# A change to a kernel

A Trainium2 kernel in raw Bass. Each change is traced through the code before it is run; then its result is given, and at the end why.

## The inputs

From the reference program:

~~~python
D_MODEL = 1024
BATCH = 1
SEQ = 512
DEPTH = 1
N_META = 16
GRID_W = 64
Q_BLOCK = 128
HEAD_DIM = 64
ROPE_THETA = 10000.0
EPS = 1e-6
A_HEADS = 8
A_KV_HEADS = 2
A_GROUP = A_HEADS // A_KV_HEADS
A_WIDTH = A_HEADS * HEAD_DIM
A_KV_WIDTH = A_KV_HEADS * HEAD_DIM
B_HEADS = 4
B_VDIM = 2 * HEAD_DIM
B_WIDTH = B_HEADS * B_VDIM
MIX_WIDTH = A_WIDTH + B_WIDTH
IN_WIDTH = A_WIDTH + 2 * A_KV_WIDTH + 3 * B_WIDTH
D_FF = -(-8 * D_MODEL // (3 * 256)) * 256
MLA_HEADS = 8
MLA_Q_RANK = 384
MLA_KV_RANK = 256
MLA_NOPE_DIM = 64
MLA_ROPE_DIM = 32
MLA_V_DIM = 64
MLA_QK_DIM = MLA_NOPE_DIM + MLA_ROPE_DIM
FOX_HEADS = 8
FOX_HEAD_DIM = 64
FOX_WIDTH = FOX_HEADS * FOX_HEAD_DIM
MIX_WIDTH_2 = MLA_HEADS * MLA_V_DIM + FOX_WIDTH
BLOCK_Q = 128
IN_SPLITS = (MLA_Q_RANK, MLA_KV_RANK, MLA_ROPE_DIM, FOX_WIDTH, FOX_WIDTH, FOX_WIDTH, FOX_HEADS)
IN_WIDTH_2 = sum(IN_SPLITS)
PEER_HEADS = 8
N_KEYS = 128
N_EXPERTS = N_KEYS * N_KEYS
PEER_QDIM = 256
PEER_HALF = PEER_QDIM // 2
def setup_inputs(seed=0):
    out = dict(first_inputs(seed))
    for name, value in second_inputs(seed + 1).items():
        if name != "x":
            out[name + "_2"] = value
    return out
def setup_inputs(seed=0):
    import zlib
    import numpy as np
    out = dict(_drawn_inputs(seed))
    spreads = {}
    factors = {'a_q_norm_g': 8.0,
     'a_k_norm_g': 8.0,
     'b_lambda_k1': 8.0,
     'b_lambda_q2': 8.0,
     'b_ada_2': 7.54,
     'norm1_g_2': 8.0,
     'mla_qa_g_2': 8.0,
     'mla_kva_g_2': 8.0,
     'w_uq_2': 2.899,
     'mla_q_g_2': 8.0,
     'mla_k_g_2': 8.0,
     'fox_q_g_2': 8.0,
     'fox_k_g_2': 8.0,
     'norm2_g_2': 8.0}
    for name, (base, spread) in spreads.items():
        noise = np.random.default_rng([zlib.crc32(name.encode()), seed]).standard_normal(out[name].shape)
        drawn = base * np.exp(spread * noise) if base else spread * noise
        out[name] = __import__('jax').numpy.asarray(drawn.astype(out[name].dtype))
    for name, factor in factors.items():
        out[name] = (out[name] * factor).astype(out[name].dtype)
    return out
~~~

## The kernel

This version passes the check below. Parts that the changes do not touch are left out, as marked.

~~~python
from contextlib import ExitStack
import numpy as np
import concourse.bass as bass
from concourse import mybir
ALU = mybir.AluOpType
ACT = mybir.ActivationFunctionType
F32 = mybir.dt.float32
F32R = mybir.dt.float32r
I32 = mybir.dt.int32
U32 = mybir.dt.uint32
AX = mybir.AxisListType
P = 128
D = 1024
KD = D // P
T = 4
META = 16
KEYS = T * P + META
HALF = KEYS // 2
FF = 2816
NF = FF // P
EPS = 1e-6
HD = 64
SCALE = HD ** -0.5
LAM_INIT = 0.2
MLA_QK = 96
MLA_SCALE = MLA_QK ** -0.5
QR, KVR = 384, 256
LAT = 680
HEADS2 = 16
PH, TOPK, NKEYS = 8, 16, 128
SLOTS = PH * TOPK
DT = T - 1
DN = DT * P
# ... lines 34 to 41 stand in the diff
UR, VR, GB, RW = 3, 3, 4, 3
NCAND = 16 + 15 * 8
FIRST_ROW, LAST_ROW = 4, NE - AHEAD
LOW = -3.0e38
MASK = -(2.0 ** 100)
CH = 2048
W_IN, W_OUT = 0, 9
W_GU = W_OUT + 4
W_DOWN = W_GU + NF
W_IN2 = W_DOWN + NF // 2
W_LAT = W_IN2 + 9
W_O2 = W_LAT + 3
W_PQ = W_O2 + 4
NCHUNK = W_PQ + 8
WR = 6
C_G1, C_GF, C_N1, C_N2, C_BADA, C_QA, C_KVA, NCOL = 0, 8, 16, 24, 32, 80, 83, 85
K_ID, K_TRIU, K_MASK, K_ONES, K_IOTA, K_FREQ, NCONST = 0, 128, 256, 384, 512, 528, 544
RA_ROPE, RA_SUB, RA_LAM, NRA = 0, 512, 640, 896
RB_C, RB_MQ, RB_MK, RB_FQ, RB_FK, RB_BF, NRB = 0, 1024, 1120, 1216, 1280, 1344, 1352
TWO_PI = 2.0 * np.pi
PI2_A = 6.28125
# ... lines 63 to 66 left out
def build(nc, wst, wada, x_in, meta_in, cols_in, rowsa_in, rowsb_in, rope_in, const_in, pos_in,
          subk_in, peer_u, peer_v, out):
    ctx = ExitStack()
    with ctx:
        def sb(name, shape, dt=F32):
            return ctx.enter_context(nc.sbuf_tensor(name, shape, dt))
        def sem(name):
            return ctx.enter_context(nc.semaphore(name))
        def cut(arena, at, *dims):
            n = int(np.prod(dims))
            v = arena[:, at:at + n]
# ... lines 78 to 86 left out
        ps = ctx.enter_context(nc.psum_tensor("ps", [P, 8, 512], F32))
# ... lines 88 to 171 left out
        qktok = [[cut(r2, at, 8, MLA_QK), cut(r2, at + 768, 8, MLA_QK)] for at in (12960, 14496)]
# ... lines 173 to 198 left out
        keys = cut(r1, 10720, NKEYS)
# ... lines 200 to 215 left out
        gst = cut(r2, 16960, 2, T * PH)
        stage = [cut(big, NKEYS * HT * b, NKEYS, HT) for b in range(2)]
        one = [[cut(r1, CHUNK * P * (2 * b + a), CHUNK, P) for a in range(2)] for b in range(4)]
        slotT = [gates[:, 0, 0:384], gates[:, 0, 384:768], r1[:, 10240:10624]]
        xback = [cut(big, 8192 + D * i, D) for i in range(T)]
        hot = cut(r2, 0, 2, SLOTS, TOPK)
# ... lines 222 to 225 left out
        picks = [v.rearrange("p (a s) -> p a s", a=2) for v in (gates[:, 0, 768:1024], r1[:, 10848:11104], rowsb[:, 0:256])]
        gring = cut(big, 0, 2, 2 * DT, GB * HT)
# ... lines 228 to 247 left out
        u_by_key, v_by_key = (w.rearrange("(a b) d -> a b d", b=NKEYS) for w in (peer_u, peer_v))
        xd = nc.dram_tensor("xd", (T, P, D), F32).ap()
        gd = nc.dram_tensor("gd", (2 * DT, P, NKEYS * HT), F32).ap()
# ... lines 251 to 278 left out
        fc_acc = sem("fc_acc")
        la_rms, la_n, la_tr, la_T, la_acc, la_ev = (
            sem(n) for n in ("la_rms", "la_n", "la_tr", "la_T", "la_acc", "la_ev"))
        mq_red, mq_rms, mq_tok, mq_tr, mq_ev = (sem(n) for n in ("mq_red", "mq_rms", "mq_tok", "mq_tr", "mq_ev"))
        s2_ready, max2, exp2, pt2, pt2_done, av2, o2_done = (
            sem(n) for n in ("s2_ready", "max2", "exp2", "pt2", "pt2_done", "av2", "o2_done"))
        h2_tr, h2_ev, qp_acc, qp_ev, sk_acc, sk_ev = (
            sem(n) for n in ("h2_tr", "h2_ev", "qp_acc", "qp_ev", "sk_acc", "sk_ev"))
        hd_ready, top_done, gate_exp, picks_ready, slot_tr, slot_ready = (
            sem(n) for n in ("hd_ready", "top_done", "gate_exp", "picks_ready", "slot_tr", "slot_ready"))
        one_ready, g_acc, g_ev = (sem(n) for n in ("one_ready", "g_acc", "g_ev"))
        g_out = [[sem(f"g_out{b}{q}") for q in range(4)] for b in range(2)]
        g_in = [sem(f"g_in{i}") for i in range(2)]
        u_load = [sem(f"u_load{i}") for i in range(UR)]
        v_load = [sem(f"v_load{i}") for i in range(VR)]
        keys_acc, u_tr, u_hi_done, u_lo_done, v_hi_done, v_lo_done = (
            sem(n) for n in ("keys_acc", "u_tr", "u_hi_done", "u_lo_done", "v_hi_done", "v_lo_done"))
        a_acc, a_ready, w_done, ew_hi_done, ew_lo_done, v_acc = (
            sem(n) for n in ("a_acc", "a_ready", "w_done", "ew_hi_done", "ew_lo_done", "v_acc"))
        u_in = [sem(f"u_in{i}") for i in range(RW)]
        v_in = [sem(f"v_in{i}") for i in range(RW)]
# ... lines 300 to 306 stand in the diff
        ln_base = [0, 5, 9, 13]
        def chunk(eng, c):
            eng.wait_ge(w_load[c % WR], 16 * (c // WR + 1))
        def high_of(c):
            if c < W_GU:
                return (mid_hi if c < W_OUT + 2 else w2_hi)[:, (c - W_OUT) % 2, :]
            if c < W_LAT:
                return (w_hi if c < W_IN2 else w2_hi)[:, (c - W_GU) % 2, :]
            return (w2_hi if c < W_O2 + 2 else o2_hi)[:, (c - W_O2) % 2, :]
        def split_no(c):
            return c - W_OUT + 1 - (W_O2 - W_LAT if c >= W_O2 else 0)
        def passes(w_parts, h_parts):
            (whi, wlo), (hhi, hlo) = w_parts, h_parts
            return ((whi, hhi), (wlo, hhi), (whi, hlo))
        gate_at = (NF - 5, NF - 3)
        def rows_of(t):
            return P if t < T else META
        pv_jobs = []
        for t in range(T):
            for h in range(8):
                pv_jobs.append((t, 16 * t + h, 1, h))
            for h in range(4):
                pv_jobs.append((t, 16 * t + 8 + 2 * h, 2, h))
# ... lines 330 to 332 left out
        for d in range(SLOTS):
            rows3.append((0, d))
            if d >= 24:
                rows3.append((1, d - 24))
        rows3 += [(1, n) for n in range(SLOTS - 24, SLOTS)]
        def row_step(n):
            return FIRST_ROW + n * (LAST_ROW - FIRST_ROW) // len(rows3)
        def rows_at(i):
            return [n for n in range(len(rows3)) if row_step(n) == i]
        dots_step = [row_step(rows3.index((0, 16 * h + 15))) for h in range(PH)]
        head_step = [max(3 * h, row_step(rows3.index((0, 16 * h))) - 10) for h in range(PH)]
        def tops_at(i):
            return [(h, part) for h in range(PH) for part in range(3) if i == head_step[h] + part]
        def stage_free(eng, n):
            if n >= 2:
                for q in range(4):
                    eng.wait_ge(g_out[n % 2][q], 16 * (n // 2))
        def gates_out(eng, q):
            for b in range(2):
                eng.wait_ge(g_out[b][q], 16 * DT)
        def in_bank(s):
            return 3 if s % 2 and s < 2 * AHEAD else 1
        def acc_bank(j):
# ... lines 356 to 362 stand in the diff
        block = ctx.enter_context(nc.Block())
        @block.sync
        def _(sp):
            for t in range(T):
                sp.dma_start(x[:, t, :], x_in[t]).then_inc(x_in_s[t], 16)
            for c in range(WR):
                sp.dma_start(ring[:, c, :], wst[c]).then_inc(w_load[c], 16)
            whole = (NCHUNK - WR) // WR
            with sp.Fori(0, whole) as i:
                for c in range(WR):
                    sp.wait_ge(w_used, i * WR + (c + 1))
                    sp.dma_start(ring[:, c, :], wst[bass.ds(i * WR + (WR + c), 1), :, :].rearrange("a p n -> p (a n)")
                                 ).then_inc(w_load[c], 16)
            for c in range(WR * (whole + 1), NCHUNK):
                sp.wait_ge(w_used, c - WR + 1)
                sp.dma_start(ring[:, c % WR, :], wst[c]).then_inc(w_load[c % WR], 16)
            def load_u(j):
                if j >= UR:
                    sp.wait_ge(u_tr, 2 * (j - UR) + 2)
                sp.dma_start(uraw[:, j % UR, :], u_by_key[:, j, :]).then_inc(u_load[j % UR], 16)
# ... lines 383 to 401 left out
            sp.wait_ge(g_acc, DT * NCH)
# ... lines 403 to 423 left out
            sp.dma_start(out[DT], xback[DT]).then_inc(y_out, 16)
            for t in range(DT):
# ... lines 426 to 429 left out
        def _(pool):
            pool.memset(qz, 0.0).then_inc(setup_pool, 1)
            def split(c):
# ... lines 433 to 435 left out
                pool.tensor_tensor(w_lo[:, c % WR, :], ring[:, c % WR, :], high_of(c).bitcast(F32),
                                   ALU.subtract).then_inc(w_lo_done, 1)
# ... lines 438 to 440 left out
            pool.wait_ge(exp_done, 16 * (T - 1) + 8)
            split(W_OUT + 2)
            split(W_OUT + 3)
            pool.wait_ge(mixt_ev, T)
            for m in range(48):
                if m == 4:
                    pool.wait_ge(out_acc, 4 * T)
                    pool.dma_start(crow, rowsb_in[:, RB_C:RB_C + D].broadcast_to([P, D])).then_inc(crow_in_s, 16)
                if m >= 4:
                    pool.wait_ge(ada_used, m - 3)
                pool.dma_start(adar[:, m % 4, :], wada[m]).then_inc(ada_load[m % 4], 16)
            pool.wait_ge(gate_ev, 2)
            pool.wait_ge(ln_tr, 13)
            pool.memset(ftok, 0.0)
            pool.drain()
            pool.memset(ftok[:, 0:2, :, HD:HD + 1], 1.0)
            pool.memset(ftok[:, 2:4, :, HD + 1:HD + 2], 1.0)
            pool.drain().then_inc(setup_pool, 1)
            pool.wait_ge(exp2, HEADS2 * (T - 1) + 8)
            split(W_O2)
# ... lines 461 to 475 stand in the diff
                rows, got, done, table = ((urows, u_in, u_row, peer_u), (vrows, v_in, v_row, peer_v))[kind]
                if kind == 0 and n % TOPK == 0:
                    pool.wait_ge(idx_ready, n // TOPK + 1)
                if n >= RW:
                    pool.wait_ge(done, n - RW + 1)
                pool.indirect_dma_start(rows[n % RW], None, table, bass.IndirectOffsetOnAxis(ap=idx[:, n:n + 1], axis=0)
                                        ).then_inc(got[n % RW], 16)
        @block.scalar
        def _(act):
            act.dma_start(const[:], const_in).then_inc(const_in_s, 16)
            act.dma_start(cols[:], cols_in).then_inc(const_in_s, 16)
            act.dma_start(xmeta[0:META, :], meta_in).then_inc(x_in_s[4], 16)
            act.dma_start(ropec, rope_in).then_inc(rope_in_s, 16)
            act.dma_start(ropeg, rowsa_in[:, 0:512].broadcast_to([P, 512])).then_inc(rope_in_s, 16)
            act.dma_start(rowsa[:], rowsa_in[:, 512:NRA].broadcast_to([P, NRA - 512])).then_inc(rope_in_s, 16)
            act.dma_start(rowsb[:], rowsb_in[:, D:NRB].broadcast_to([P, NRB - D])).then_inc(rowsb_in_s, 16)
            act.dma_start(pos[:], pos_in).then_inc(rowsb_in_s, 16)
            def norm(layer, tiles, junk):
                for t in tiles:
                    o, n = ln_base[layer] + t, rows_of(t)
# ... lines 496 to 518 left out
            def pj_evac(j):
# ... lines 520 to 525 left out
                if n in (0, 1, 3, 4):
                    h = 4 * n if n < 2 else 8 + 4 * (n - 3)
                    act.activation(qz[0:64, h:h + 4:2, s:s + P], b[0:64], ACT.Copy)
                    act.activation(qz[64:P, h + 1:h + 4:2, s:s + P], b[64:P], ACT.Copy).then_inc(pj_ev, 1)
                elif n == 2:
                    act.activation(kTa[:, :, s:s + r], b[:, :, 0:r], ACT.Copy).then_inc(pj_ev, 1)
                else:
                    act.activation(kTb[:, 2 * (n - 5):2 * (n - 5) + 2, s:s + r], b[:, :, 0:r],
                                   ACT.Copy).then_inc(pj_ev, 1)
            for j, (n, t) in enumerate(pj_jobs):
# ... lines 536 to 538 left out
                if n < 7:
# ... lines 540 to 545 left out
                    if n == 2:
                        act.activation(va[0:r, t, :], b[:, P:256], ACT.Copy)
                    act.activation(raw[0:r, j % 3, 0:w], b[:, 0:w], ACT.Copy)
                else:
                    act.activation(vb[0:r, t, (n - 7) * 256:(n - 6) * 256], b, ACT.Copy)
# ... lines 551 to 557 left out
            def high_part(c):
# ... lines 559 to 561 left out
                act.activation(high_of(c), ring[:, c % WR, :], ACT.Copy).then_inc(w_hi_done, 1)
# ... lines 563 to 570 left out
            def prob_evac(p):
# ... lines 572 to 574 left out
                act.activation(probT[:, p % 2, 0:512], ps[:, 4 + p % 2, :], ACT.Copy).then_inc(pta_done, 1)
# ... lines 576 to 586 left out
            def mix_and_norm(first, layer, junk):
                for t in range(T + 1):
                    if t < T:
                        act.wait_ge(mixt_tr, first + t + 1)
                        act.activation(h_hi[:, :, t * P:(t + 1) * P],
                                       ps[:, 0:2, :].rearrange("p a (b n) -> p (a b) n", n=P),
                                       ACT.Copy).then_inc(mixt_ev, 1)
# ... lines 594 to 600 left out
            def high_act(g):
                if g >= 2:
                    act.wait_ge(w_used, W_DOWN + g - 1)
                act.activation(a_hi[:, g % 2], aT[:, 2 * g:2 * g + 2, :], ACT.Copy).then_inc(a_hi_done, 1)
# ... lines 605 to 608 left out
            for f in range(NF):
# ... lines 610 to 616 left out
                for g in range(2):
                    if f == gate_at[g] + 1:
                        act.wait_ge(gate_acc, g + 1)
                        act.activation(gates[:, g, :].rearrange("p (a b) -> p a b", a=2),
                                       ps[:, 4 + 2 * g:6 + 2 * g, :], ACT.Copy).then_inc(gate_ev, 1)
# ... lines 622 to 632 left out
            def fx_evac(k):
# ... lines 634 to 637 left out
                act.activation(dst[:, h:h + 4, t * P:(t + 1) * P],
                               ps[:, k % 4, :].rearrange("p (a n) -> p a n", a=4), ACT.Copy).then_inc(fx_ev, 1)
            def latent_squares(t):
                for i, (at, n) in enumerate(((0, QR), (QR, KVR))):
                    act.drain()
                    act.activation(lat_junk[:, 0:n], lat[:, t, at:at + n], ACT.Square, scale=n ** -0.5, bias=zero[:],
# ... lines 644 to 647 left out
            for j in range(9 * T):
# ... lines 649 to 654 left out
                if n < 3:
                    first = 256 * ((n + 2) % 3)
                    w = min(256, LAT - first)
                    act.activation(lat[:, t, first:first + w], b[:, 0:w], ACT.Copy)
                elif n < 7:
# ... lines 660 to 664 left out
                    act.activation(fraw[:, k % 2, :], b, ACT.Copy)
                else:
                    act.activation(v_fox[:, t, 256 * (n - 7):256 * (n - 6)], b, ACT.Copy)
# ... lines 668 to 683 left out
            act.activation(pair_r[:, 0, :], ident, ACT.Copy)
            act.activation(pair_r[:, 1, :], maskt, ACT.Copy)
            def latent_evac(t):
                for g in range(4):
                    dst = qT_mla if g < 2 else kT_mla
                    act.wait_ge(mq_tr, 4 * t + g + 1)
                    act.activation(dst[0:MLA_QK, 4 * (g % 2):4 * (g % 2) + 4, t * P:(t + 1) * P],
                                   ps[0:MLA_QK, 6 + g % 2, :].rearrange("p (a n) -> p a n", a=4),
                                   ACT.Copy).then_inc(mq_ev, 1)
            for t in range(T):
# ... lines 694 to 703 left out
                act.activation(qtok, ps[:, 2:4, 0:384].rearrange("p a (b n) -> p a b n", n=MLA_QK), ACT.Copy)
                kv = ps[:, 4:6, :].rearrange("p a (b n) -> p (a b) n", n=P)
                act.activation(ktok[:, :, 0:64], kv[:, :, 0:64], ACT.Copy)
                act.activation(v_mla[:, t, :].rearrange("p (h n) -> p h n", h=8), kv[:, :, 64:P], ACT.Copy)
                act.activation(ktok[:, :, 64:96], each(lat[:, t, 640:672], 8), ACT.Copy)
# ... lines 709 to 718 left out
            for i in range(T * HEADS2 + 1):
# ... lines 720 to 728 left out
                if i >= 1:
# ... lines 730 to 734 left out
                    act.activation(probT2[:, u % 2, 0:n], ps[:, 2 + u % 2, 0:n], ACT.Copy).then_inc(pt2_done, 1)
            mix_and_norm(T, 3, xn4)
            act.wait_ge(h2_tr, 1)
            act.activation(h2.rearrange("p (a b) -> p a b", a=2), ps[:, 4:6, :], ACT.Copy).then_inc(h2_ev, 1)
            def u_high(s):
# ... lines 740 to 742 left out
                act.activation(uT_hi[:, s % 2], ps[:, in_bank(s), :].rearrange("p (k n) -> p k n", k=KD // 2), ACT.Copy
                               ).then_inc(u_hi_done, 1)
            def v_high(i):
# ... lines 746 to 748 left out
                act.activation(v_hi[:, i % 2, :], vraw[:, i % VR, :], ACT.Copy).then_inc(v_hi_done, 1)
            def w_high(i):
# ... lines 751 to 753 left out
                act.activation(ew_hi[:, i % 2, :], w_of[:, i % 2, :], ACT.Copy).then_inc(ew_hi_done, 1)
# ... lines 755 to 760 left out
            def u_rest(s):
# ... lines 762 to 764 left out
                act.activation(uT_lo[:, s % 2], ps[:, in_bank(s), :].rearrange("p (k n) -> p k n", k=KD // 2), ACT.Copy
                               ).then_inc(u_lo_done, 1)
            for c in range(17):
                if c < 16:
                    act.wait_ge(qp_acc, c + 1)
                    if c >= 4:
                        act.wait_ge(sk_acc, c - 3)
                    act.activation(qpT[:, c % 4, :], ps[:, c % 4, :], ACT.Copy).then_inc(qp_ev, 1)
                if c >= 1:
                    act.wait_ge(sk_acc, c)
                    act.activation(scf[:, :, (c - 1) * P:c * P],
                                   ps[:, 4 + (c - 1) % 4, :].rearrange("p (t n) -> p t n", t=T),
                                   ACT.Copy).then_inc(sk_ev, 1)
            def slots_evac(t):
                act.wait_ge(slot_tr, t + 1)
                act.activation(slotT[t], ps[:, 2, 0:384], ACT.Copy).then_inc(slot_ready, 1)
            def half_evac(s):
                if s + 1 < 2 * AHEAD:
                    u_rest(s + 1)
                if s % 2 and s < 2 * AHEAD - 1:
                    gelu(s // 2)
# ... lines 786 to 792 stand in the diff
            act.wait_ge(x_out, 16 * T)
            u_high(0)
            u_high(1)
# ... lines 796 to 805 stand in the diff
                    h, at = n * CHUNK // HT, n * CHUNK % HT
# ... lines 807 to 814 stand in the diff
                        act.wait_ge(g_ev, n + 1)
                        for q in range(4):
                            act.dma_start(gd[h][:, 32 * HT * q:32 * HT * q + 32 * HT],
                                          stage[h % 2][:, 32 * q:32 * q + 32, :].rearrange("p e t -> p (e t)")).then_inc(g_out[h % 2][q], 16)
                    for s in halves_after(n):
                        half_evac(s)
            for s in range(2 * LAST, 2 * AHEAD):
                half_evac(s)
            w_high(0)
            v_high(0)
            def gate_exp3(h):
                act.wait_ge(top3, h + 1)
                g = gate[:, DT, TOPK * h:TOPK * h + TOPK]
                act.activation(g, g, ACT.Exp, bias=zero[:]).then_inc(gate3, 1)
            def gelu3(h):
                act.wait_ge(dots_done, h + 1)
                d = dots[:, TOPK * h:TOPK * h + TOPK]
                act.activation(d, d, ACT.Gelu_apprx_tanh, bias=zero[:]).then_inc(gelu_done, 1)
            for i in range(NE):
                s = 2 * (i + AHEAD)
                if i + AHEAD - 1 < NE:
# ... lines 836 to 843 left out
                for h in range(PH):
# ... lines 845 to 849 left out
        def _(v):
# ... lines 851 to 853 left out
            def norm(layer, tiles, buf):
# ... lines 855 to 862 left out
                def evac(t):
# ... lines 864 to 872 left out
                    if layer == 3:
# ... lines 874 to 876 left out
                        v.tensor_tensor(dst, dst, over(shift, n), ALU.add).then_inc(ln_hT, 1)
                        return
                    at = slice(t * P, t * P + n)
                    full, high, low = (h_full if layer == 1 else h2_full)[:, :, at], h_hi[:, :, at], (h_lo if layer == 1 else h2_lo)[:, :, at]
                    v.tensor_tensor(full, src, over(g, n), ALU.mult)
                    v.drain()
                    if layer == 2:
                        v.tensor_tensor(full, full, over(mod[:, 0:KD], n), ALU.add)
# ... lines 885 to 887 left out
                    v.tensor_tensor(low, full, high.bitcast(F32), ALU.subtract).then_inc(ln_hT, 1)
# ... lines 889 to 904 left out
            def pj_reduce(j):
# ... lines 906 to 908 left out
                v.tensor_reduce(qst[0:r, j % 4, 0, 0:hh],
                                sqb[0:r, j % 2, 0:64 * hh].rearrange("p (h d) -> p h d", h=hh), AX.X, ALU.add)
# ... lines 911 to 913 left out
            def pj_rope(j):
# ... lines 915 to 935 left out
                if n == 2:
                    dst = tok[0:r, j % 3, :].rearrange("p (h two d) -> p h two d", h=2, two=2)
                    rb3 = rb[0:r, 0:w].rearrange("p (h d) -> p h d", h=hh)
                    v.tensor_tensor(dst[:, :, 0, :], straight, rb3, ALU.add)
                    v.tensor_tensor(dst[:, :, 1, :], straight, rb3, ALU.add)
                    v.drain().then_inc(pj_tok, 1)
                else:
                    v.tensor_tensor(tok[0:r, j % 3, :], ra[0:r, :], rb[0:r, :], ALU.add).then_inc(pj_tok, 1)
# ... lines 944 to 953 left out
            v.tensor_reduce(neglam[:, 0:2], xr[:, 0:128].rearrange("p (a d) -> p a d", a=2), AX.X,
                            ALU.add).then_inc(once_dve, 1)
            v.wait_ge(once_act, LAM_EXP)
            v.tensor_tensor(neglam[:, 0:1], neglam[:, 3:4], neglam[:, 2:3], ALU.subtract)
            v.drain()
            v.tensor_scalar(neglam[:, 1:2], neglam[:, 0:1], LAM_INIT, None, ALU.subtract)
            v.drain()
            def low_part(c):
                v.wait_ge(w_hi_done, split_no(c))
                v.tensor_tensor(w_lo[:, c % WR, :], ring[:, c % WR, :], high_of(c).bitcast(F32),
                                ALU.subtract).then_inc(w_lo_done, 1)
            def mixed_low(first, t, low):
                v.wait_ge(mixt_ev, first + t + 1)
                at = slice(t * P, (t + 1) * P)
                v.tensor_tensor(low[:, :, at], ps[:, 0:2, :].rearrange("p a (b n) -> p (a b) n", n=P),
                                h_hi[:, :, at].bitcast(F32), ALU.subtract).then_inc(mixt_lo, 1)
            def score_max(s):
                v.wait_ge(s_ready, s + 1)
                v.tensor_reduce(sst[:, 0, s:s + 1], ps[:, 2 * (s % 2):2 * (s % 2) + 2, 0:HALF], AX.XY, ALU.max)
                v.drain()
                v.tensor_scalar(sst[:, 1, s:s + 1], sst[:, 0, s:s + 1], -SCALE, None, ALU.mult).then_inc(max_ready, 1)
            def finish_probs(i):
# ... lines 976 to 979 left out
                if n == 2:
# ... lines 981 to 984 left out
                    v.scalar_tensor_tensor(out=prob[:, s % 4, :], in0=prob[:, (s + 1) % 4, :], scalar=coef[:, c:c + 1],
                                           in1=prob[:, s % 4, :], op0=ALU.mult, op1=ALU.add)
# ... lines 987 to 992 left out
            def head_out(i):
# ... lines 994 to 1000 left out
                else:
                    at = 512 + P * h
                    v.tensor_scalar(mixed[:, t, at:at + P], ps[:, 6 + i % 2, o:o + P], sst[:, 3, s:s + 1], None,
# ... lines 1004 to 1015 left out
            for t in range(T):
# ... lines 1017 to 1020 left out
                v.tensor_reduce(ost[:, 0, 4 * t:4 * t + 4], sqo.rearrange("p (h d) -> p h d", h=4), AX.X,
                                ALU.add).then_inc(sub_sq, 1)
# ... lines 1023 to 1033 left out
            def low_act(g):
                v.wait_ge(a_hi_done, g + 1)
                v.tensor_tensor(a_lo[:, g % 2], aT[:, 2 * g:2 * g + 2, :], a_hi[:, g % 2].bitcast(F32),
                                ALU.subtract).then_inc(a_lo_done, 1)
            scaled, evac = norm(1, range(T), xn1)
            for t in range(T):
                if t + 1 < T:
                    mixed_low(0, t + 1, h_lo)
                for n in range(4):
                    v.wait_ge(out_acc, 4 * t + n + 1)
                    xs = x[:, t, 256 * n:256 * n + 256]
                    v.tensor_tensor(xs, xs, ps[:, 4 + n, 0:256], ALU.add).then_inc(out_add, 1)
# ... lines 1046 to 1052 left out
            v.tensor_scalar(ctmp, ctmp, 1.0, None, ALU.add)
# ... lines 1054 to 1058 left out
            def modulation(m):
                v.wait_ge(ada_load[m % 4], 16 * (m // 4 + 1))
                v.tensor_tensor_reduce(out=adar[:, m % 4, :], in0=adar[:, m % 4, :], in1=crow, scale=1.0, scalar=0.0,
                                       op0=ALU.mult, op1=ALU.add, accum_out=mod[:, m:m + 1])
                v.drain().then_inc(ada_used, 1)
            for f in range(NF):
# ... lines 1065 to 1071 left out
                if f == 16:
                    v.tensor_tensor(mod[:], mod[:], cols[:, C_BADA:C_BADA + 48], ALU.add)
                    v.drain()
                for g in range(2):
                    if f == gate_at[g] - 1:
                        scale = mod[:, 24 * g + KD:24 * g + 2 * KD]
                        gain = cols[:, C_N1 + KD * g:C_N1 + KD * g + KD]
                        v.scalar_tensor_tensor(out=gs[:, g, :], in0=scale, scalar=1.0, in1=gain, op0=ALU.add, op1=ALU.mult)
# ... lines 1080 to 1086 left out
            for t in range(T):
                for half in range(2):
                    v.wait_ge(down_acc, 2 * t + half + 1)
                    xs = x[:, t, 512 * half:512 * half + 512]
                    v.tensor_tensor(xs, xs, ps[:, 2 * t + half, :], ALU.add).then_inc(down_add, 1)
# ... lines 1092 to 1104 left out
            v.tensor_tensor(y.rearrange("p (t h) -> p t h", t=T), lat[:, :, 672:680],
                            each(rowsb[:, RB_BF - D:RB_BF - D + 8], T), ALU.add)
# ... lines 1107 to 1111 left out
            v.tensor_tensor(logf[:, 2, :], logf[:, 2, :], logf[:, 1, :], ALU.subtract).then_inc(once_dve, 1)
# ... lines 1113 to 1119 left out
            for q, quarter in ((2, 0.25), (3, 0.0)):
                red = trig[:, q, :]
                v.tensor_scalar(turn, ang, 1.0 / TWO_PI, quarter, ALU.mult, ALU.add)
                v.drain()
                v.tensor_scalar(turn, turn, ROUND, None, ALU.add)
                v.drain()
                v.tensor_scalar(turn, turn, ROUND, None, ALU.subtract)
                v.drain()
                src = ang
                for part in (PI2_A, PI2_B, PI2_C):
                    v.scalar_tensor_tensor(out=red, in0=turn, scalar=-part, in1=src, op0=ALU.mult, op1=ALU.add)
                    v.drain()
                    src = red
                if quarter:
                    v.tensor_scalar(red, red, float(np.pi / 2), None, ALU.add)
# ... lines 1135 to 1145 left out
            for k in range(17):
                if k < 16:
                    v.wait_ge(p2_ev, 3 * T + k + 1)
                    v.tensor_reduce(fst[:, 0, k, :], fsq.rearrange("p (h d) -> p h d", h=4), AX.X, ALU.add).then_inc(fx_red, 1)
# ... lines 1150 to 1153 left out
                if k >= 1:
# ... lines 1155 to 1170 left out
                    at = HD if isk else HD + 1
                    h = 4 * ((n - 3) % 2)
                    v.tensor_copy(buf[:, :, at], fcum[:, 1 if isk else 0, t, h:h + 4])
# ... lines 1174 to 1195 left out
            for t in range(T):
# ... lines 1197 to 1199 left out
                v.tensor_reduce(mst[:, 0, t, :].rearrange("p (a b) -> p a b", a=2), msq, AX.X, ALU.add).then_inc(mq_red, 1)
# ... lines 1201 to 1213 left out
                for i, buf in bufs:
# ... lines 1215 to 1220 left out
                    v.tensor_tensor(lo, rp[:, 0], rp[:, 1], ALU.subtract)
                    v.tensor_tensor(hi, rp[:, 2], rp[:, 3], ALU.add)
                    v.drain().then_inc(mq_tok, 1)
            for i in range(T * HEADS2 + 2):
                if i < T * HEADS2:
                    t, h = i // HEADS2, i % HEADS2
                    v.wait_ge(s2_ready, i + 1)
                    v.tensor_reduce(sst2[:, 0, i:i + 1], ps[:, i % 2, 0:(t + 1) * P], AX.X, ALU.max)
# ... lines 1229 to 1245 left out
            for t in range(T):
                if t + 1 < T:
                    mixed_low(T, t + 1, mid_lo)
                for n in range(4):
# ... lines 1250 to 1254 left out
                    v.tensor_tensor(xs, xs, tmp, ALU.add).then_inc(out_add, 1)
# ... lines 1256 to 1260 left out
            for t in range(DT):
# ... lines 1262 to 1264 left out
                v.tensor_tensor(hd_lo[:, :, t * P:t * P + P], full, hd_hi[:, :, t * P:t * P + P].bitcast(F32),
                                ALU.subtract).then_inc(hd_ready, 1)
            def key_tops(t, h):
                keep = topi[:, t, :].rearrange("p (a h k) -> p a h k", a=2, h=PH)[:, :, h, :]
                halves_in = [sc[:, (t * PH + h) * 256 + P * a:(t * PH + h) * 256 + P * a + P] for a in range(2)]
# ... lines 1270 to 1281 left out
            def pair_tops(t, h):
                c0, c1 = cand[:, 0, :], cand[:, 1, :]
                keep = besti[:, t, TOPK * h:TOPK * h + TOPK]
                v.tensor_scalar(c0[:, 0:16], topv[:, 1, :], topv[:, 0, 0:1], None, ALU.add)
                v.tensor_tensor(c0[:, 16:NCAND].rearrange("p (a b) -> p a b", a=15), over(topv[:, 0, 1:16], 8),
                                each(topv[:, 1, 0:8], 15), ALU.add)
# ... lines 1288 to 1291 left out
                v.match_replace(out=c1, in_to_replace=bestv[:, 0:8], in_values=c0, imm_value=LOW)
                v.drain()
                v.max(bestv[:, 8:16], c1)
                v.drain()
                v.max_index(keep[:, 8:16], bestv[:, 8:16], c1)
                return v.tensor_scalar(gate[:, t, TOPK * h:TOPK * h + TOPK], bestv, bestv[:, 0:1], None, ALU.subtract)
            def pair_ranks(pairs, raw, both, carry):
                v.tensor_scalar(raw[:, 0, :], pairs, 3, None, ALU.logical_shift_right)
                v.tensor_scalar(raw[:, 1, :], pairs, 7, None, ALU.bitwise_and)
                v.drain()
                v.tensor_copy(both, raw)
                v.drain()
                v.tensor_scalar(carry, both[:, 0, :], 1.0, 8.0, ALU.is_equal, ALU.mult)
                v.drain()
                v.tensor_scalar(both[:, 0, :], both[:, 0, :], 1.0, 0.0, ALU.subtract, ALU.max)
                v.tensor_tensor(both[:, 1, :], both[:, 1, :], carry, ALU.add)
                v.drain()
            def rank_hot(a):
                v.tensor_tensor(hot[:, a], over(ranks[:, a, :], TOPK), each(iota, SLOTS), ALU.is_equal)
                return v.drain()
# ... lines 1312 to 1324 stand in the diff
                v.drain()
# ... lines 1326 to 1338 stand in the diff
                                uT_hi[:, s % 2].bitcast(F32), ALU.subtract).then_inc(u_lo_done, 1)
            def v_low(i):
                v.wait_ge(v_hi_done, i + 1)
                v.tensor_tensor(v_lo[:, i % VR, :], vraw[:, i % VR, :], v_hi[:, i % 2, :].bitcast(F32),
                                ALU.subtract).then_inc(v_lo_done, 1)
            def w_mul(i):
                b = i // GB
                if i % GB == 0:
                    v.wait_ge(g_in[b % 2], 16 * (b // 2 + 1))
                v.wait_ge(a_ready, i + 1)
                if i >= 2:
                    v.wait_ge(v_acc, i - 1)
                v.tensor_tensor(w_of[:, i % 2, :].rearrange("p (t n) -> p t n", t=2 * DT), gring[:, b % 2, :, HT * (i % GB):HT * (i % GB) + HT],
                                act_ring[i % AHEAD].rearrange("p (t n) -> p t n", t=2 * DT), ALU.mult).then_inc(w_done, 1)
            def w_low(i):
                v.wait_ge(ew_hi_done, i + 1)
                v.tensor_tensor(ew_lo[:, i % 2, :], w_of[:, i % 2, :], ew_hi[:, i % 2, :].bitcast(F32),
# ... lines 1356 to 1370 stand in the diff
                    n = t * NCH + c
                    if n >= 4:
                        v.wait_ge(g_acc, n - 3)
                    v.tensor_tensor(one[n % 4][0], each(keys, CHUNK), over(slotT[t][:, CHUNK * c:CHUNK * c + CHUNK], NKEYS),
                                    ALU.is_equal)
                    for k in range(CHUNK):
                        at = CHUNK * c + k
                        mk = v.tensor_scalar(one[n % 4][1][:, k, :], keys, slotT[t][:, P + at:P + at + 1],
                                             slotT[t][:, 2 * P + at:2 * P + at + 1], ALU.is_equal, ALU.mult)
# ... lines 1380 to 1387 stand in the diff
            v_low(0)
            w_low(0)
            def picks3(h):
                for a in range(2):
                    v.tensor_copy(topf3[:, a, :], topi[:, DT, SLOTS * a + TOPK * h:SLOTS * a + TOPK * h + TOPK])
                pair_ranks(besti[:, DT, TOPK * h:TOPK * h + TOPK], bits3, ranks3, wrap3)
                for a in range(2):
                    v.tensor_tensor(hot3, over(ranks3[:, a, :], TOPK), each(iota, TOPK), ALU.is_equal)
                    v.drain()
                    v.tensor_tensor(hot3, hot3, each(topf3[:, a, :], TOPK), ALU.mult)
                    v.drain()
                    v.tensor_reduce(e3[:, a, :], hot3, AX.X, ALU.add)
                    v.drain()
                v.scalar_tensor_tensor(out=expf, in0=e3[:, 0, :], scalar=float(NKEYS), in1=e3[:, 1, :], op0=ALU.mult, op1=ALU.add)
                v.drain()
                v.tensor_copy(idx[:, TOPK * h:TOPK * h + TOPK], expf).then_inc(idx_ready, 1)
            def weights3(h):
                at = slice(TOPK * h, TOPK * h + TOPK)
                s = DT * PH + h
                v.wait_ge(gate3, h + 1)
                v.tensor_reduce(gst[:, 0, s:s + 1], gate[:, DT, at], AX.X, ALU.add)
# ... lines 1409 to 1412 left out
                v.scalar_tensor_tensor(out=wts[:, at], in0=dots[:, at], scalar=gst[:, 1, s:s + 1], in1=gate[:, DT, at],
                                       op0=ALU.mult, op1=ALU.mult)
                v.drain()
            def dot_row(n):
                v.wait_ge(u_in[n % RW], 16 * (n // RW + 1))
                v.tensor_tensor_reduce(out=urows[n % RW], in0=urows[n % RW], in1=h2, scale=1.0, scalar=0.0, op0=ALU.mult,
                                       op1=ALU.add, accum_out=dots[:, n:n + 1]).then_inc(u_row, 1)
                if n % TOPK == TOPK - 1:
                    v.drain().then_inc(dots_done, 1)
            def add_row(n):
# ... lines 1423 to 1426 left out
                v.scalar_tensor_tensor(out=yacc[:, n % 2, :], in0=vrows[n % RW], scalar=wts[:, n:n + 1], in1=yacc[:, n % 2, :],
                                       op0=ALU.mult, op1=ALU.add).then_inc(v_row, 1)
# ... lines 1429 to 1434 left out
            def finish3():
                v.drain()
                v.tensor_tensor(yacc[:, 0, :], yacc[:, 0, :], yacc[:, 1, :], ALU.add)
# ... lines 1438 to 1441 left out
                v.tensor_tensor(xback[DT], xback[DT], yacc[:, 0, :], ALU.add).then_inc(y_ready, 1)
# ... lines 1443 to 1446 left out
            for i in range(NE):
# ... lines 1448 to 1462 left out
                for h, part in tops_at(i):
                    if part == 0:
                        key_tops(DT, h)
                        v.drain()
                    elif part == 1:
                        pair_tops(DT, h).then_inc(top3, 1)
# ... lines 1469 to 1474 left out
            for t in range(DT):
# ... lines 1476 to 1479 left out
                v.tensor_tensor(xt, xt, y, ALU.add).then_inc(y_ready, 1)
        @block.tensor
        def _(pe):
# ... lines 1483 to 1552 left out
            def values(i):
                t, s, n, h = pv_jobs[i]
                pe.wait_ge(pta_done, i + 1)
                pe.wait_ge(ptb_done, i + 1)
                if i >= 2:
                    pe.wait_ge(o_done, i - 1)
                for k in range(T + 1):
                    r = rows_of(k)
                    vals = va[0:r, k, :] if n == 1 else vb[0:r, k, P * h:P * h + P]
                    mm = pe.matmul(ps[:, 6 + i % 2, P:2 * P], probT[0:r, i % 2, P * k:P * k + P],
                                   vals, start=(k == 0), stop=(k == T))
                mm.then_inc(av_ready, 1)
            for i in range(NPV + 2):
# ... lines 1566 to 1571 left out
                if i >= 2:
                    values(i - 2)
# ... lines 1574 to 1608 left out
            for f in range(NF):
# ... lines 1610 to 1621 left out
                if f in gate_at:
                    g = gate_at.index(f)
# ... lines 1624 to 1694 left out
            for t in range(T):
                pe.wait_ge(la_n, t + 1)
                for k in range(5):
                    bank, at = (0, P * k) if k < 3 else (1, P * (k - 3))
                    mm = pe.transpose(ps[:, bank, at:at + P], latn[:, P * k:P * k + P], ident)
# ... lines 1700 to 1752 left out
            for k in range(KD):
                mm = pe.transpose(ps[:, 4 + k // 4, P * (k % 4):P * (k % 4) + P], hT[:, k, DT * P:T * P], ident)
# ... lines 1755 to 1779 left out
            def u_transposes(s):
# ... lines 1781 to 1789 left out
                for k in range(KD // 2):
                    at = P * (KD // 2 * half + k)
                    mm = pe.matmul(ps[:, in_bank(s), P * k:P * k + P], uraw[:, j % UR, at:at + P], ident, is_transpose=True,
# ... lines 1793 to 1818 left out
            def experts_out(i, tiles):
                pe.wait_ge(v_lo_done, i + 1)
                pe.wait_ge(ew_lo_done, i + 1)
                for t in tiles:
                    for half in range(2):
                        for n, (vv, w) in enumerate(passes((v_hi[:, i % 2], v_lo[:, i % VR]), (ew_hi[:, i % 2], ew_lo[:, i % 2]))):
                            mm = pe.matmul(ps[:, 2 + 2 * t + half, :], w[:, P * t:P * t + P], vv[:, 512 * half:512 * half + 512],
                                           start=(i == 0 and n == 0), stop=(i == NE - 1 and n == 2))
                if tiles[-1] == DT - 1:
                    mm.then_inc(v_acc, 1)
            def slot_transposes(t):
                pe.wait_ge(picks_ready, t + 1)
                if t >= 1:
                    pe.wait_ge(slot_ready, t)
                for k, src in enumerate((picks[t][:, 0, :], picks[t][:, 1, :], gate[:, t, :])):
                    mm = pe.transpose(ps[:, 2, P * k:P * k + P], src, ident)
                mm.then_inc(slot_tr, 1)
            pe.wait_ge(qp_ev, 16)
            pe.wait_ge(sk_ev, 16)
            pe.wait_ge(hd_ready, DT)
            pe.matmul(ps[:, 2, 0:NKEYS], ones, triu, start=True, stop=True).then_inc(keys_acc, 1)
            u_transposes(0)
            u_transposes(1)
            pe.wait_ge(minus_ready, 1)
# ... lines 1843 to 1849 stand in the diff
                    n = t * NCH + c
                    pe.wait_ge(one_ready, n + 1)
                    if n >= 3:
                        pe.wait_ge(g_ev, n - 2)
                    for k in range(CHUNK):
                        mm = pe.matmul(ps[:, 5 + n % 3, P * k:P * k + P], one[n % 4][0][:, k, :], one[n % 4][1][:, k, :],
                                       start=True, stop=True)
                    mm.then_inc(g_acc, 1)
                    if t < DT - 1 and c == 16:
                        slot_transposes(t + 1)
                    for s in halves_after(n):
                        half_in(s)
            for s in range(2 * LAST, 2 * AHEAD):
                half_in(s)
            pe.wait_ge(a_ready, AHEAD - 1)
            for i in range(NE):
                s = 2 * (i + AHEAD)
                if i + AHEAD < NE:
                    u_transposes(s + 1)
                    experts_out(i, [0])
# ... lines 1870 to 1879 left out
def kernel(**inputs):
# ... lines 1881 to 1884 left out
    g = {k: _np.asarray(v) for k, v in inputs.items()}
# ... lines 1886 to 1930 left out
    arrays = {
# ... lines 1932 to 1934 left out
        "subk_in": g["sub_keys_2"].reshape(16, NKEYS, P).transpose(2, 0, 1).reshape(P, CH),
        "peer_u": g["peer_u_2"], "peer_v": g["peer_v_2"],
    }
    arrays = {k: _np.ascontiguousarray(v) for k, v in arrays.items()}
    nc = _bacc.Bacc("TRN2", target_bir_lowering=False, num_devices=1)
    args = {n: nc.dram_tensor(n, a.shape, _mybir.dt.from_np(a.dtype), kind="ExternalInput").ap()
            for n, a in arrays.items()}
# ... lines 1942 to 1945 left out
~~~

## The check

Each version is built for the chip and then run in the instruction-level simulator with its race detector on. The run must end, and the outputs must be finite and agree with the reference within bounds. A version can fail by a data race, a semaphore race, a deadlock, NaN or inf, wrong values, a read of memory that it has not written, or a refusal by the build. The simulator fills memory that was never written with NaN and refuses most reads of bytes that still belong to an earlier tile. The race detector takes semaphore waits and drains, with what follows from them, as order. Queue order serves between TensorE's matmuls and transposes, except in the row-tile case below; on another engine it does not order a compute instruction's write after an earlier compute instruction's read, whatever the distance. It also counts as data races, when nothing orders them, two engines on one PSUM bank and 32-partition quadrant, reads included; two matmuls from different row tiles of one tiling mode into one bank and quadrant; and two Pool instructions in which different Q7 cores both read or both write the same 16 partitions, the cores being counted from each operand's start partition. A wait on an engine's compute instruction covers its earlier compute instructions. Most reads of SBUF or PSUM bytes last written under another tensor's name are refused, padding included.

## Change 1, to the kernel above

~~~diff
--- before.py
+++ after.py
@@ -34,8 +34,10 @@
 NE = NKEYS
 AHEAD = 26
 INX = 10
-FIRST = 9
+FIRST = 8
 LAST = AHEAD - 3
+LOOKUPS = {2: 6, 6: 4}
+LAST_TOPS = (1, 0, 2)
 HT = P // 2
 CHUNK = 4
 NCH = P // CHUNK
@@ -300,7 +302,6 @@
         top3, gate3, idx_ready, dots_done, gelu_done, u_row, v_row = (
             sem(n) for n in ("top3", "gate3", "idx_ready", "dots_done", "gelu_done", "u_row", "v_row"))
         y_ready, y_out, x_out, x_back = sem("y_ready"), sem("y_out"), sem("x_out"), sem("x_back")
-        ranks_ready, hot_ready = sem("ranks_ready"), sem("hot_ready")
         minus_ready, u_less = sem("minus_ready"), sem("u_less")
         pj_jobs = [(n, t) for n in range(9) for t in range(T + (n in (2, 5, 6, 7, 8)))]
         QK = sum(n < 7 for n, _ in pj_jobs)
@@ -356,7 +357,12 @@
             return 4 if j % 2 == 0 and j < AHEAD else 0
         HALVES = 2 * (LAST - FIRST)
         def halves_after(n):
-            done = [2 * FIRST + HALVES * m // (DT * NCH) for m in (n, n + 1)]
+            extra = sum(LOOKUPS.values())
+            done = []
+            for m in (n, n + 1):
+                t, c = m // NCH, m % NCH
+                past = m + extra * min(t, DT - 1) + sum(w for at, w in LOOKUPS.items() if at < c and t < DT - 1)
+                done.append(2 * FIRST + HALVES * past // (DT * NCH + extra * (DT - 1)))
             return range(done[0], done[1])
         def each_pick(a):
             return topf[:, a, :].rearrange("p (h r) -> p h r", h=PH).unsqueeze(2).broadcast_to([P, PH, TOPK, TOPK])
@@ -461,15 +467,6 @@
             split(W_O2 + 1)
             pool.wait_ge(w_used, W_PQ)
             pool.dma_start(subk, subk_in).then_inc(subk_in_s, 16)
-            def slot_keys(t):
-                pool.wait_ge(ranks_ready, t + 1)
-                for a in range(2 if t else 1):
-                    hk = hot[:, a].rearrange("p (h k) r -> p h k r", h=PH)
-                    mk = pool.tensor_tensor(hk, hk, each_pick(a), ALU.mult)
-                mk.then_inc(hot_ready, 1)
-            slot_keys(0)
-            for t in range(1, DT):
-                slot_keys(t)
             for q in range(2, 4):
                 gates_out(pool, q)
             for kind, n in rows3:
@@ -786,7 +783,7 @@
                 if s + 2 <= 2 * AHEAD:
                     u_high(s + 2)
             def gate_exps(t):
-                act.wait_ge(top_done, 8 * DT - DT + t + 1)
+                act.wait_ge(top_done, 8 * DT - DT + LAST_TOPS.index(t) + 1)
                 act.activation(gate[:, t, :], gate[:, t, :], ACT.Exp, bias=zero[:]).then_inc(gate_exp, 1)
             act.wait_ge(qp_acc, 16)
             act.activation(minus, ident, ACT.Copy, scale=-1.0).then_inc(minus_ready, 1)
@@ -796,10 +793,13 @@
             u_rest(0)
             for s in range(2 * FIRST):
                 half_evac(s)
-                if s in (11, 13, 15):
-                    gate_exps((s - 11) // 2)
-                if s == 15:
+                if s == 4:
+                    gate_exps(0)
+                if s == 10:
                     slots_evac(0)
+                if s == 14:
+                    gate_exps(1)
+                    gate_exps(2)
             for t in range(DT):
                 for c in range(NCH):
                     n = t * NCH + c
@@ -807,8 +807,8 @@
                     if at == 0:
                         stage_free(act, h)
                     act.wait_ge(g_acc, n + 1)
-                    act.activation(stage[h % 2][:, :, at:at + CHUNK].rearrange("p e t -> p t e"),
-                                   ps[:, 5 + n % 3, :].rearrange("p (t e) -> p t e", t=CHUNK), ACT.Copy).then_inc(g_ev, 1)
+                    act.activation(stage[h % 2][:, :, at:at + CHUNK],
+                                   ps[:, 5 + n % 3, :].rearrange("p (t e) -> p e t", t=CHUNK), ACT.Copy).then_inc(g_ev, 1)
                     if t < DT - 1 and c == 16:
                         slots_evac(t + 1)
                     if at + CHUNK == HT:
@@ -1312,13 +1312,15 @@
             def tile_ranks(t):
                 v.tensor_copy(topf.rearrange("p a s -> p (a s)"), topi[:, t, :])
                 pair_ranks(besti[:, t, :], rank_bits, ranks, wrap)
-                if t == 0:
-                    rank_hot(0).then_inc(ranks_ready, 1)
-                    rank_hot(1)
-                else:
-                    rank_hot(0)
-                    rank_hot(1).then_inc(ranks_ready, 1)
-            def tile_picks(t):
+            def tile_keys(t, a):
+                rank_hot(a)
+                hk = hot[:, a].rearrange("p (h k) r -> p h k r", h=PH)
+                v.tensor_tensor(hk, hk, each_pick(a), ALU.mult)
+                v.drain()
+                v.tensor_reduce(picks[t][:, a, :], hot[:, a], AX.X, ALU.add)
+                if a:
+                    v.drain().then_inc(picks_ready, 1)
+            def tile_gates(t):
                 v.wait_ge(gate_exp, t + 1)
                 g = gate[:, t, :].rearrange("p (h k) -> p h k", h=PH)
                 v.tensor_reduce(gst[:, 0, PH * t:PH * t + PH], g, AX.X, ALU.add)
@@ -1326,13 +1328,6 @@
                 v.reciprocal(gst[:, 1, PH * t:PH * t + PH], gst[:, 0, PH * t:PH * t + PH])
                 v.drain()
                 v.tensor_tensor(g, g, over(gst[:, 1, PH * t:PH * t + PH], TOPK), ALU.mult)
-                if t == 0:
-                    hk = hot[:, 1].rearrange("p (h k) r -> p h k r", h=PH)
-                    v.tensor_tensor(hk, hk, each_pick(1), ALU.mult)
-                    v.drain()
-                v.wait_ge(hot_ready, t + 1)
-                v.tensor_reduce(picks[t], hot, AX.X, ALU.add)
-                v.drain().then_inc(picks_ready, 1)
             def u_low(s):
                 v.wait_ge(u_hi_done, s + 1)
                 v.tensor_tensor(uT_lo[:, s % 2], ps[:, in_bank(s), :].rearrange("p (k n) -> p k n", k=KD // 2),
@@ -1356,15 +1351,19 @@
                                 ALU.subtract).then_inc(ew_lo_done, 1)
             for h in range(PH):
                 v.wait_ge(sk_ev, 2 * h + 2)
-                for t in range(DT):
+                for t in range(DT) if h < PH - 1 else LAST_TOPS:
                     key_tops(t, h)
                     v.drain()
                     pair_tops(t, h).then_inc(top_done, 1)
-            tile_ranks(0)
+                    if h == PH - 1 and t == 0:
+                        v.drain()
+                        tile_ranks(0)
+                        tile_keys(0, 0)
+                        tile_gates(0)
+                        tile_keys(0, 1)
             v.wait_ge(keys_acc, 1)
             v.tensor_scalar(keys, ps[:, 2, 0:NKEYS], 1.0, None, ALU.subtract)
             v.drain()
-            tile_picks(0)
             for t in range(DT):
                 v.wait_ge(slot_ready, t + 1)
                 for c in range(NCH):
@@ -1380,8 +1379,10 @@
                     mk.then_inc(one_ready, 1)
                     if t < DT - 1 and c == 2:
                         tile_ranks(t + 1)
+                        tile_gates(t + 1)
+                        tile_keys(t + 1, 0)
                     if t < DT - 1 and c == 6:
-                        tile_picks(t + 1)
+                        tile_keys(t + 1, 1)
             u_low(2 * AHEAD)
             gates_out(v, 1)
             w_mul(0)
@@ -1843,7 +1844,7 @@
             u_rest(0)
             for s in range(2 * FIRST):
                 half_in(s)
-                if s == 15:
+                if s == 10:
                     slot_transposes(0)
             for t in range(DT):
                 for c in range(NCH):
~~~

### Trace

**Step 1. Hunks in order.**
- Constants: `FIRST` goes from 9 to 8; `LOOKUPS` and `LAST_TOPS` are new.
- Semaphores: `ranks_ready` and `hot_ready` are removed.
- `halves_after`: weighted spread of the halves.
- Pool: `slot_keys` and its waits are removed, so Pool no longer touches `hot`.
- Scalar: `gate_exps` gets a new threshold, and its calls move to s = 4 and s = 14. `slots_evac(0)` moves to s = 10. The stage copy permutes its PSUM input instead of its output.
- Vector: `tile_picks` is split into `tile_keys` and `tile_gates`. Tile 0's lookups move inside the h = 7 loop, ahead of the `keys` read of PSUM bank 2. Later tiles run at c = 2 and c = 6.
- Tensor: `slot_transposes(0)` moves from s = 15 to s = 10.

**Step 2. Does `halves_after` still cover every half once?** `extra` = 10, `HALVES` = 2*(23-8) = 30, and the denominator is 96 + 20 = 116.
- m = 0 gives 16 = `2 * FIRST`.
- m = 31 has past = 31 + 10 = 41, and m = 32 has past = 32 + 10 = 42, so the tile boundary is monotone.
- m = 96 has t = 3 and c = 0, so past = 96 + 10*2 = 116 and done = 46 = `2 * LAST`.

Each range begins where the previous one ended. The prologue covers 0..15 and the tail 46..51. Scalar and Tensor share the function, so their sequences agree.

**Step 3. Do the `top_done` thresholds match the new order?** After h = 6 the count is 21. At h = 7 the order is t = 1, 0, 2, giving 22, 23, 24. `gate_exps(0)` waits for 21 + 1 + 1 = 23, `gate_exps(1)` for 22 and `gate_exps(2)` for 24. `gate_exp` rises in the order 0, 1, 2, and `tile_gates(t)` waits for t + 1. The values are right.

**Step 4. Can Vector's new wait in the h = 7 loop hang?** `tile_gates(0)` waits for `gate_exp` >= 1. Scalar raises it at s = 4, after `half_evac(0..4)`. The visible first-phase low parts are Scalar's own `u_rest`, and Vector's `u_low` is first called at `2 * AHEAD`. `top_done` 23 precedes `tile_gates(0)` on Vector. The bodies of `half_in` and `u_rest` are partly left out, but nothing printed makes a cycle. Scalar's `slots_evac(0)` at s = 10 waits on `slot_tr`, which Tensor raises at its own s = 10 after `picks_ready`. `picks_ready` needs only `gate_exp` 1, already raised at s = 4. No cycle appears.

**Step 5. Are the removed Pool waits all gone?** `ranks_ready` was awaited only in `slot_keys`, and `hot_ready` only in `tile_picks`. Both users are deleted. Pool next runs `gates_out`, whose own waits remain.

**Step 6. Is `tile_keys` ordered within Vector?** `rank_hot(a)` ends in a drain. The in-place multiply over [P, 8, 16, 16] is followed by a drain, then the reduce into `picks[t][:, a, :]`. For a = 1 a further drain raises `picks_ready`, which also covers the a = 0 reduce and the multiply of `gate[:, 0, :]` in `tile_gates(0)`. `topf` is rewritten only in the next `tile_ranks`, after those drains. Operands are SBUF on Vector with one free reduction axis, so they are legal. Whether `ranks` or `topf` alias buffers of the remaining t = 2 tops rests on left-out lines.

**Step 7. Is the stage copy the same map?** Formerly out [p, t, e] took in [p, t, e]; now out [p, e, t] takes in [p, e, t], with the input permuted over the same 512 columns. Values agree and both patterns are within the operand dimensions. It is a 4-byte PSUM read by Scalar, which is legal.

**Step 8. Who still needs PSUM bank 2 when `slot_transposes(0)` writes it?** Before the tile loop, Tensor issues
`pe.matmul(ps[:, 2, 0:NKEYS], ones, triu, ...).then_inc(keys_acc, 1)`.
Vector reads it with
`v.tensor_scalar(keys, ps[:, 2, 0:NKEYS], 1.0, None, ALU.subtract)`.
`slot_transposes(0)` then writes `ps[:, 2, P * k:P * k + P]` for k = 0..2, columns 0..383 on all partitions. Its k = 0 output is exactly the key columns.

In the old text the `keys` read and a drain came before `tile_picks(0)`, whose last drain raised `picks_ready`. Tensor's `pe.wait_ge(picks_ready, t + 1)` therefore covered the read.

In the new text Vector's order at h = 7 is:
1. tops of t = 1;
2. tops of t = 0;
3. `tile_ranks(0)`, `tile_keys(0, 0)`, `tile_gates(0)`, `tile_keys(0, 1)`, which raises `picks_ready` to 1;
4. tops of t = 2;
5. `v.wait_ge(keys_acc, 1)` and the `keys` read.

So `picks_ready` = 1 says nothing about the read.

**Step 9. Could another wait order them, a left-out one included?** After the `keys` read, Vector's next events are a drain without an increment, then `v.wait_ge(slot_ready, 1)`. `slot_ready` comes from `slots_evac(0)`, which waits on `slot_tr`, raised by these very transposes. The first later increment from Vector is `one_ready`, beyond that wait. A wait in `half_in(0..10)` on anything Vector raises after the read would therefore be a deadlock. So no unseen wait can order the read before the transposes. In the other direction, Vector waits before the read only for what is raised before the transposes, `keys_acc` and `gate_exp` 1 among it. The two are unordered both ways.

**Step 10. What follows from it?** The Trainium skill's PSUM page says a Tensor write and a Vector read in one bank and quadrant collide. Here the bytes overlap too, and if the transposes land first, `keys` holds slot indices minus 1. `slots_evac(0)` also reads bank 2 by Scalar, unordered with Vector's read, which is a second conflict.

**Step 11. Weighing.** No build refusal or hang shows in the printed lines. The bank 2 conflict exists on every schedule by lack of order; wrong gates are a possible consequence only in some timings. The forecast is a data race between Tensor's `slot_transposes(0)` and Vector's `keys` read.

Verdict before the run: it fails with a data race (chance of passing: 4 in 100).

### Result

The version failed with a data race.

~~~text
PsumBankConflict: PSUM bank conflict (core 0): DVE READ(ps) and the earlier PE WRITE(ps) both use PSUM bank 2, partitions 0-31, and nothing orders them: the earlier instruction is PE instruction #5476 and engine DVE is only synchronized with PE instructions through #5371.
Prior Instruction I-19723 :  PE Matmult out=[dt.float32@ps_set+1280:[[4096, 128], [1, 128]]] in=[dt.float32@const_set:[[544, 128], [1, 128]], dt.float32@r2_set+16448:[[17312, 128], [1, 128]]] start_tensor_calc=True stop_tensor_calc=True is_transpose=True tile_size=(128, 128) tile_position=(0, 0)  update:S[slot_tr]++1
Current Instruction I-9628 : DVE TensorScalarPtr wait:S[keys_acc]>=1 out=[dt.float32@r1_set+10720:[[11360, 128], [1, 128]]] in=[dt.float32@ps_set+1024:[[4096, 128], [1, 128]], 1] op0=AluOpType.subtract reverse0=False op1=AluOpType.bypass reverse1=False apply_transpose=False is_tensor_scalar_addr=False is_scalar_tensor_tensor=False is_tensor_tensor_scan=False negate_second_output=False 
~~~

## Trying a fix

Step 8 found this fault. PE #5476 updates `slot_tr`: it is the k = 2 transpose of `slot_transposes(0)`, writing from `ps_set+1280`. I-9628 is Vector's `keys` read at `ps_set+1024`. The read must precede the drain that raises `picks_ready`, without delaying tile 0's lookups.

~~~diff
--- before.py
+++ after.py
@@ -1358,10 +1358,10 @@
                     if h == PH - 1 and t == 0:
                         v.drain()
+                        v.wait_ge(keys_acc, 1)
+                        v.tensor_scalar(keys, ps[:, 2, 0:NKEYS], 1.0, None, ALU.subtract)
                         tile_ranks(0)
                         tile_keys(0, 0)
                         tile_gates(0)
                         tile_keys(0, 1)
-            v.wait_ge(keys_acc, 1)
-            v.tensor_scalar(keys, ps[:, 2, 0:NKEYS], 1.0, None, ALU.subtract)
             v.drain()
             for t in range(DT):
~~~

The drain that raises `picks_ready` now follows the `keys` read, so both the transposes and `slots_evac(0)` come after it. Tensor raises `keys_acc` after `sk_ev` 16, `qp_ev` 16 and `hd_ready`, none of which needs the h = 7 tops, so no cycle appears. The kept drain still separates the last tops from the tile loop. The new risk is that scratch of the t = 2 tops overlaps `keys` in `r1`; its cuts are left out. A fault that the first one hid is also possible. Chance of passing: 82 in 100.

The patched version passed the check.

The run confirms that the order and the `r1` placement of `keys` hold in the simulator; it was not run on a chip. The patch cures the fault and keeps tile 0's lookups ahead of the last tops. They now also wait for `keys_acc` and the `keys` read, a small loss of independence. That the scratch of the t = 2 tops avoids `keys` rested on left-out cuts.

## Why change 1 failed

The rule comes from the check's text: two engines on one PSUM bank and 32-partition quadrant with nothing ordering them count as a race. Before the change, the `keys` read and a drain preceded `tile_picks(0)`, whose last drain raised `picks_ready`, so Tensor's wait covered the read.

A chip is exposed too: the Trainium skill's PSUM page says such overlaps raise `PSUM_COLLISION` and spoil reads.

The trace in hindsight. Steps 8 and 9 decided it. The recount agrees with step 2 (41 and 42 at m = 31 and 32, 116 at m = 96, halves 16 to 46) and with step 3 (thresholds 23, 22 and 24). Step 8 singled out k = 0, whose columns overlap the keys; the message names k = 2 in the same bank, under the same missing order. Step 10's second conflict, `slots_evac(0)` against the Vector read, is absent from the patched version, since `slot_tr` now follows that read. Steps 4 and 6 rested partly on left-out lines (the `half_in` and `u_rest` bodies, aliases of `ranks` and `topf`); the passing run shows no failure there in the simulator.

To carry over. When work that raises a semaphore is moved earlier on an engine, list the accesses, reads and writes, that used to stand before that increment and now follow it. Check whether the waiter, or work that follows it on another engine, uses the same PSUM bank and quadrant, even only to read, or touches the same bytes elsewhere with at least one of the two writing, and whether another wait orders them.
